# Forward pass of two transformer blocks with several mixers and gated FFNs

A Trainium2 kernel in Tile, and a series of changes to it. Each change is traced through the code, then its result is given.

Weights arrive as one tape of units: `Stream` loads each unit into a `wraw` tile, splits it into a rounded part `whi` and a remainder `wlo`, and hands units out in the fixed order of `PLAN`. `mm3` forms each product from three matmuls on these parts, accumulating in PSUM banks of one tag with eight slots. The activations `h`, `xh` and `xl` stay in SBUF for the whole kernel, while each mixer opens its own pools and closes them when it is done. Scalar and Vector read the banks out, GpSimd does masks and a few elementwise steps, and each FFN runs in two halves of eleven column blocks. The scheduler derives the waits that the data needs from tile accesses, and a tile's slot comes free only after its last accessor.

## The inputs

The reference program's inputs, by name, type and shape:

~~~text
x: float32 [1, 512, 1024]
norm_mix_g: float32 [1, 1024]
w_in: float32 [1, 1024, 5136]
b_gate: float32 [1, 2, 1024]
w_alpha_up: float32 [1, 16, 256]
b_alpha: float32 [1, 256]
gla_norm_g: float32 [1, 512]
w_branch_sb: float32 [1, 512, 1024]
w_branch_gla: float32 [1, 512, 1024]
w_out: float32 [1, 1024, 1024]
norm_ffn_g: float32 [1, 1024]
w_ffn_in: float32 [1, 1024, 5632]
conv_w: float32 [1, 3, 2816]
conv_b: float32 [1, 2816]
w_ffn_out: float32 [1, 2816, 1024]
norm_final_g: float32 [1024]
c_2: float32 [1, 1024]
ada_w_2: float32 [2, 1024, 6144]
ada_b_2: float32 [2, 6144]
ev_w_in_2: float32 [1, 1024, 1280]
ev_w_pool_2: float32 [1, 4, 128, 128]
ev_b_pool_2: float32 [1, 4, 128]
ev_pool_scale_2: float32 [1, 512]
ev_q_gain_2: float32 [1, 64]
ev_k_gain_2: float32 [1, 64]
ev_w_out_2: float32 [1, 1024, 1024]
od_w_in_2: float32 [1, 1024, 3104]
od_conv_w_2: float32 [1, 5, 1024]
od_conv_b_2: float32 [1, 1024]
od_gate_b_2: float32 [1, 32]
od_head_gain_2: float32 [1, 8, 128]
od_w_out_2: float32 [1, 1024, 1024]
ffn_w1_2: float32 [2, 1024, 2816]
ffn_w3_2: float32 [2, 1024, 2816]
ffn_w2_2: float32 [2, 2816, 1024]
~~~

## The kernel

This version passes the check below. Parts that the changes do not touch are left out, as marked.

~~~python
from contextlib import ExitStack
import numpy as np
import concourse.bass as bass
import concourse.tile as tile
from concourse import mybir
from concourse._compat import with_exitstack
F32 = mybir.dt.float32
F32R = mybir.dt.float32r
U32 = mybir.dt.uint32
AF = mybir.ActivationFunctionType
ALU = mybir.AluOpType
AX = mybir.AxisListType
P = 128
D = 1024
T = 512
KC = D // P
TB = T // P
FF = 2816
NF = FF // P
EPS = 1e-6
NEG = -1e30
POOL_W = (2, 4, 8, 16)
HALVES = ((0, 11), (11, 22))
DEINT = np.concatenate([np.arange(0, 64, 2), np.arange(1, 64, 2)])
def _r(a, b):
    return np.arange(a, b)
def _k_major(units, key, src, layer, cols, kc=KC):
    for k in range(0, kc, 2):
        units.append(((key, k // 2), src, layer, [(kk * P, cols) for kk in (k, k + 1)]))
def _columns(units, key, src, layer, cols, kc=KC):
    units.append((key, src, layer, [(k * P, cols) for k in range(kc)]))
# ... lines 32 to 102 left out
PLAN = plan()
def _blocks(unit):
    key, src, layer, bl = unit
    for b in bl:
        yield b if len(b) == 4 else (b[0], b[1], src, layer)
WIDTHS = [sum(len(b[1]) for b in _blocks(u)) for u in PLAN]
OFFS = np.concatenate([[0], np.cumsum(WIDTHS)]).astype(int).tolist()
# ... lines 110 to 123 left out
_PC = [("norm_mix_g", 8), ("b_gate", 16), ("b_alpha", 2), ("gla_norm_g", 4), ("norm_ffn_g", 8), ("conv_w", 66),
# ... lines 125 to 131 left out
NPC = _n
def pack_params(inp):
    out = np.zeros((P, NPC), np.float32)
    for name, (c0, c) in PCOL.items():
        a = np.asarray(inp[name])
        if name in ("ev_q_gain_2", "ev_k_gain_2"):
            out[:, c0] = np.tile(a[0][DEINT], 2)
        elif name == "od_gate_b_2":
            for r, o in ((0, 0), (32, 16), (64, 8), (96, 24)):
                out[r:r + 8, c0] = a[0][o:o + 8]
        else:
            out[:, c0:c0 + c] = a.reshape(c, P).T
    return out
def constants():
# ... lines 146 to 162 left out
    c["cos"] = np.tile(np.cos(ang).T, (4, 1))
    c["sin"] = np.tile(np.sin(ang).T, (4, 1))
    ic = []
    for w in POOL_W:
        lo, hi = np.clip(t - w // 2, 0, T), np.clip(t + w - w // 2, 0, T)
        ic.append(np.tile((1.0 / (hi - lo))[None, :], (P, 1)))
# ... lines 169 to 173 left out
def chunk_mask():
    i = np.arange(P)
    m = (i[:, None] <= i[None, :]) & (i[:, None] // 64 == i[None, :] // 64)
    return np.tile(m.astype(np.uint32), (1, 4))
CONST = constants()
# ... lines 179 to 182 left out
class Stream:
    def __init__(self, nc, tape, raw, split, ahead=(4, 2)):
        self.nc, self.tape, self.raw_pool, self.pool = nc, tape, raw, split
        self.ahead = ahead
        self.raws, self.parts = {}, {}
        self.n_raw = self.n_split = self.n = 0
    def load(self, upto):
        while self.n_raw < min(upto, len(PLAN)):
            i = self.n_raw
            w = WIDTHS[i]
            t = self.raw_pool.tile([P, w], F32, name="wraw", tag="wraw")
            self.nc.sync.dma_start(
                out=t, in_=self.tape[OFFS[i] * P:(OFFS[i] + w) * P].rearrange("(p c) -> p c", p=P))
            self.raws[i] = t
            self.n_raw += 1
    def split(self, upto):
        while self.n_split < min(upto, len(PLAN)):
            i = self.n_split
            self.load(i + 1)
            raw = self.raws.pop(i)
            w = WIDTHS[i]
            hi = self.pool.tile([P, w], F32R, name="whi", tag="whi")
            lo = self.pool.tile([P, w], F32R, name="wlo", tag="wlo")
            self.nc.scalar.activation(out=hi, in_=raw, func=AF.Copy)
            self.nc.vector.tensor_tensor(out=lo, in0=raw, in1=hi.bitcast(F32), op=ALU.subtract)
            self.parts[i] = (hi, lo)
            self.n_split += 1
    def get(self, key):
        i = self.n
        assert PLAN[i][0] == key, (PLAN[i][0], key)
        self.load(i + self.ahead[0])
        self.split(i + self.ahead[1])
        self.n += 1
        return self.parts.pop(i)
@with_exitstack
def tile_two_blocks(ctx, tc, tape, xT, par, ada, cb, w_up, const, cmask, out, stop=None):
    nc = tc.nc
    V, A, G, PE = nc.vector, nc.scalar, nc.gpsimd, nc.tensor
    pers = ctx.enter_context(tc.tile_pool(name="pers", bufs=1))
    raw_p = ctx.enter_context(tc.tile_pool(name="raw", bufs=3))
    spl_p = ctx.enter_context(tc.tile_pool(name="spl", bufs=3))
    tmp = ctx.enter_context(tc.tile_pool(name="tmp", bufs=2))
    psp = ctx.enter_context(tc.tile_pool(name="ps", bufs=8, space=bass.MemoryType.PSUM))
    def bank(name="ps"):
        return psp.tile([P, T], F32, name=name, tag="ps")
    h = [pers.tile([P, T], F32, name=f"h{c}") for c in range(KC)]
    for c in range(KC):
        nc.gpsimd.dma_start(out=h[c], in_=xT[c])
    pt = pers.tile([P, NPC], F32, name="pt")
    nc.scalar.dma_start(out=pt, in_=par)
    def pc(name, i=0, n=1, rows=slice(0, P)):
        c0 = PCOL[name][0] + i
        return pt[rows, c0:c0 + n]
    def const_tile(pool, name, rows=P, tag=None):
        c0, w = COFF[name]
        t = pool.tile([rows, w], F32, name=f"c_{name}", tag=tag or f"c_{name}")
        nc.scalar.dma_start(out=t, in_=const[:rows, c0:c0 + w])
        return t
    cn = {k: const_tile(pers, k) for k in ("mean_v", "mean_h", "ident", "rot")}
    mean1, powers, epst = (pers.tile([P, n], F32, name=k) for k, n in (("mean1", 1), ("powers", TB), ("epst", 1)))
# ... lines 243 to 245 left out
    def rounded(pool, src, name):
        t = pool.tile(list(src.shape), F32R, name=f"r_{name}", tag=f"r_{name}")
        V.tensor_copy(out=t, in_=src)
        return t
    W = Stream(nc, tape, raw_p, spl_p)
    W.load(4)
    xh = [pers.tile([P, T], F32R, name=f"xh{c}") for c in range(KC)]
    xl = [pers.tile([P, T], F32R, name=f"xl{c}") for c in range(KC)]
    mod = [pers.tile([P, 48], F32, name=f"mod{l}") for l in range(2)]
    mraw = [pers.tile([P, 48], F32, name=f"mraw{l}") for l in range(2)]
    def mm3(ps, w, x, start, stop):
        PE.matmul(ps, w[0], x[0], start=start, stop=False)
        PE.matmul(ps, w[0], x[1], start=False, stop=False)
        PE.matmul(ps, w[1], x[0], start=False, stop=stop)
    def wcol(u, k, w=P, m=P):
        return u[0][:, k * w:k * w + m], u[1][:, k * w:k * w + m]
    def project(ps, u, w=P, m=P, n=KC, x=None):
        for k in range(n):
            mm3(ps, wcol(u, k, w, m), (xh[k], xl[k]) if x is None else x[k], k == 0, k == n - 1)
    def split_sb(src, hi, lo):
        A.activation(out=hi, in_=src, func=AF.Copy)
        V.tensor_tensor(out=lo, in0=src, in1=hi.bitcast(F32), op=ALU.subtract)
    def split_ps(src, hi, lo, scale=1.0):
        A.activation(out=hi, in_=src, func=AF.Copy, scale=scale)
        if scale == 1.0:
            V.tensor_tensor(out=lo, in0=src, in1=hi.bitcast(F32), op=ALU.subtract)
        else:
            V.scalar_tensor_tensor(out=lo, in0=src, scalar=scale, in1=hi.bitcast(F32), op0=ALU.mult, op1=ALU.subtract)
    def rms_scale(ps, name):
        r = tmp.tile([P, T], F32, name=name, tag="rstd")
        A.activation(out=r, in_=ps, func=AF.Ln, bias=epst[:, 0:1])
        A.activation(out=r, in_=r, func=AF.Exp, scale=-0.5)
        return r
    def sigmoid_sb(out, in_):
        A.activation(out=out, in_=in_, func=AF.Exp, scale=-1.0)
        A.activation(out=out, in_=out, func=AF.Ln, bias=1.0)
        A.activation(out=out, in_=out, func=AF.Exp, scale=-1.0)
    class SquareSum:
        def __init__(self, g=None):
            self.g, self.n, self.acc = g, 0, None
        def add(self, c):
            if c == 0:
                if self.g is None:
                    sq = tmp.tile([P, T], F32, name="sqa", tag="sqa", bufs=1)
                else:
                    sq = tmp.tile([P, T], F32, name="sqag", tag="rstd")
            else:
                sq = tmp.tile([P, T], F32, name="sq", tag="sq")
            if self.g is None:
                A.activation(out=sq, in_=h[c], func=AF.Square)
            else:
                A.activation(out=sq, in_=h[c], func=AF.Square, scale=self.g[:, c:c + 1])
            if c == 0:
                self.acc = sq
            elif c < KC - 1:
                V.tensor_tensor(out=self.acc, in0=self.acc, in1=sq, op=ALU.add)
            else:
                self.last = sq
        def mean(self, name):
            ps = bank("ps_ms")
            for tb in range(TB):
                t = slice(tb * P, tb * P + P)
                PE.matmul(ps[:, tb:tb + 1], self.acc[:, t], mean1, start=True, stop=False)
                PE.matmul(ps[:, tb:tb + 1], self.last[:, t], mean1, start=False, stop=True)
            m = tmp.tile([P, TB], F32, name=name, tag=name, bufs=1)
            V.tensor_scalar(out=m, in0=ps[:, :TB], scalar1=EPS, scalar2=None, op0=ALU.add)
            return m
        def scale(self):
            m = self.mean("msq")
            G.tensor_tensor(out=m, in0=m, in1=powers, op=ALU.pow)
            return spread_tokens(m)
    def spread_tokens(m):
        ps = bank("ps_rs")
        for tb in range(TB):
            PE.matmul(ps[:, tb * P:(tb + 1) * P], m[:, tb:tb + 1].to_broadcast([P, P]), cn["ident"],
                      start=True, stop=True)
        return ps
    def normed(rstd, gain, shift=None):
        for c in range(KC):
            t = tmp.tile([P, T], F32, name="xn", tag="xn")
            V.scalar_tensor_tensor(out=t, in0=h[c], scalar=gain[:, c:c + 1], in1=rstd, op0=ALU.mult, op1=ALU.mult)
            if shift is None:
                split_sb(t, xh[c], xl[c])
            else:
                A.activation(out=xh[c], in_=t, func=AF.Identity, bias=shift[:, c:c + 1])
                V.scalar_tensor_tensor(out=xl[c], in0=t, scalar=shift[:, c:c + 1], in1=xh[c].bitcast(F32),
                                       op0=ALU.add, op1=ALU.subtract)
    def natural(key, sink):
        pss = [bank("ps_nat") for _ in range(TB)]
        for k2 in range(KC // 2):
            u = W.get((key, k2))
            for kk in range(2):
                k = 2 * k2 + kk
                w = (u[0][:, kk * 512:(kk + 1) * 512], u[1][:, kk * 512:(kk + 1) * 512])
                for tb in range(TB):
                    s = slice(tb * P, tb * P + P)
                    mm3(pss[tb], (xh[k][:, s], xl[k][:, s]), w, k == 0, k == KC - 1)
        for tb in range(TB):
            sink(tb, pss[tb])
    def k_first(get, n=4):
        pss = [bank("ps_kf") for _ in range(n)]
        for k2 in range(KC // 2):
            u = get(k2)
            for kk in range(2):
                k = 2 * k2 + kk
                for j in range(n):
                    c = kk * 512 + j * P
                    mm3(pss[j], (u[0][:, c:c + P], u[1][:, c:c + P]), (xh[k], xl[k]), k == 0, k == KC - 1)
        return pss
    ada_q = [(l, j) for l in range(2) for j in range(48)]
    def condition(pool):
        scb = pool.tile([P, D], F32, name="scb", tag="scb", bufs=1)
        cbt = pool.tile([P, D], F32, name="cbt", tag="adaw", bufs=3)
        nc.scalar.dma_start(out=cbt, in_=cb)
        A.activation(out=scb, in_=cbt, func=AF.Silu)
        return scb
    def ada_steps(n, pool, scb):
        for _ in range(min(n, len(ada_q))):
            l, j = ada_q.pop(0)
            t = pool.tile([P, D], F32, name="adaw", tag="adaw", bufs=3)
            nc.gpsimd.dma_start(out=t, in_=ada[l, j])
            V.scalar_tensor_tensor(out=t, in0=t, scalar=1.0, in1=scb, op0=ALU.mult, op1=ALU.mult,
                                   accum_out=mraw[l][:, j:j + 1])
            if j == 47:
                V.tensor_tensor(out=mod[l], in0=mraw[l], in1=pc("ada_b_2", 48 * l, 48), op=ALU.add)
                for s in (8, 32):
                    V.tensor_scalar(out=mod[l][:, s:s + 8], in0=mod[l][:, s:s + 8], scalar1=1.0, scalar2=None,
                                    op0=ALU.add)
    def ffn(name, first, up, gated, after):
        with ExitStack() as c2:
            pool = c2.enter_context(tc.tile_pool(name=f"{name}p", bufs=2))
            big = c2.enter_context(tc.tile_pool(name=f"{name}g", bufs=1))
            scb = condition(pool) if ada_q else None
            gh = [big.tile([P, T], F32R, name=f"gh{i}") for i in range(11)]
            gl = [big.tile([P, T], F32R, name=f"gl{i}") for i in range(11)]
            for half, (i0, i1) in enumerate(HALVES):
                for i in range(i0, i1):
                    if half == 0 and i < 2:
                        if i == 0:
                            four = k_first(lambda k2: W.get((name, "first", k2)))
                        pa, pg = four[2 * i], four[2 * i + 1]
                    else:
                        pa, pg = bank("ps_a"), bank("ps_g")
                        project(pa, W.get((name, "a", i)))
                        project(pg, W.get((name, "g", i)))
                    up(pool, i, pa, pg, gh[i - i0], gl[i - i0])
                    if name != "f2":
                        ada_steps(2 if half else 3, pool, scb)
                for n in range(KC):
                    ps = bank("ps_o")
                    f = 0
                    for part, nb in enumerate((6, 5)):
                        u = W.get((name, "o", half, n, part))
                        for b in range(nb):
                            mm3(ps, wcol(u, b), (gh[f], gl[f]), f == 0, f == 10)
# ... lines 401 to 404 left out
    def add_h(n, ps):
        V.tensor_tensor(out=h[n], in0=ps, in1=h[n], op=ALU.add)
    def dump():
        for c in range(KC):
            nc.sync.dma_start(out=out[c], in_=h[c])
# ... lines 410 to 412 left out
    normed(ssum.scale(), pc("norm_mix_g", 0, 8))
    mixc = ctx.enter_context(ExitStack())
    osp = mixc.enter_context(tc.tile_pool(name="osp", bufs=1))
    oh, ol = [None] * 8, [None] * 8
    for c in range(4, 8):
        oh[c], ol[c] = osp.tile([P, T], F32R, name=f"oh{c}"), osp.tile([P, T], F32R, name=f"ol{c}")
    gla = mixc.enter_context(ExitStack())
    gp = gla.enter_context(tc.tile_pool(name="gp", bufs=1))
    g2 = gla.enter_context(tc.tile_pool(name="g2", bufs=2))
    sr = [gp.tile([P, T], F32, name=f"sr{c}") for c in range(4)]
    for c, ps in enumerate(k_first(lambda k2: W.get(("gr", k2)))):
        A.activation(out=sr[c], in_=ps, func=AF.Silu)
    gv = [gp.tile([P, 512], F32, name=f"gv{tb}") for tb in range(TB)]
    natural("gv", lambda tb, ps: A.activation(out=gv[tb], in_=ps, func=AF.Copy))
    wup = gp.tile([16, 256], F32, name="wup")
    nc.scalar.dma_start(out=wup, in_=w_up)
    scanm = const_tile(gp, "scan")
    cmk = gp.tile([P, T], U32, name="cmk")
    nc.scalar.dma_start(out=cmk, in_=cmask)
    ga = gp.tile([16, T], F32, name="ga")
    ps = bank("ps_ga")
    project(ps[:16, :], W.get("ga"), w=16, m=16)
    V.tensor_copy(out=ga, in_=ps[:16, :])
    gE = []
    for c in range(2):
        ps = bank("ps_al")
        PE.matmul(ps, wup[:, c * P:(c + 1) * P], ga, start=True, stop=True)
        a = g2.tile([P, T], F32, name="ga_a", tag="g_t1")
        e = g2.tile([P, T], F32, name="ga_e", tag="g_t2")
# ... lines 442 to 446 left out
        cum = g2.tile([P, T], F32, name="cum", tag="g_t2")
        V.tensor_tensor_scan(out=cum, data0=scanm, data1=a, initial=0.0, op0=ALU.mult, op1=ALU.add)
        eq = gp.tile([P, T], F32, name=f"eq{c}")
        ei = gp.tile([P, T], F32, name=f"ei{c}")
        ee = gp.tile([P, T], F32, name=f"ee{c}")
# ... lines 452 to 457 left out
        dec = gp.tile([P, 8], F32, name=f"dec{c}")
# ... lines 459 to 461 left out
    for c in range(2):
        ps = bank("ps_gq")
        project(ps, W.get(("gq", c)))
        t = gE[c][0]
        V.scalar_tensor_tensor(out=t, in0=ps, scalar=0.125, in1=gE[c][0], op0=ALU.mult, op1=ALU.mult)
        gq.append(t)
    for c in range(2):
        ps = bank("ps_gk")
        project(ps, W.get(("gk", c)))
        t = gE[c][1]
        V.tensor_tensor(out=t, in0=ps, in1=gE[c][1], op=ALU.mult)
# ... lines 473 to 476 left out
    sbp = mixc.enter_context(tc.tile_pool(name="sbp", bufs=1, side="right"))
    svh = [sbp.tile([P, 512], F32R, name=f"svh{tb}") for tb in range(TB)]
    svl = [sbp.tile([P, 512], F32R, name=f"svl{tb}") for tb in range(TB)]
    natural("sv", lambda tb, ps: split_ps(ps, svh[tb], svl[tb]))
    attm = [gp.tile([P, T], F32, name=f"attm{i}") for i in range(2)]
    for t in attm:
        G.memset(t, 0.0)
    for c in range(2):
# ... lines 485 to 487 left out
        kn = g2.tile([P, T], F32, name="kn", tag="kn")
        A.activation(out=kn, in_=kt, func=AF.Copy)
        st = gp.tile([P, 8, P], F32, name=f"st{c}")
        G.memset(st[:, 0, :], 0.0)
        dss = [bank("ps_ds") for _ in range(2)]
        def ds(n, rows=slice(0, P)):
            return dss[n % 2][rows, (n // 2) * P:(n // 2 + 1) * P]
        for n in (0, 2, 4, 6, 1, 3, 5):
            b, r = n // 2, 64 * (n % 2)
            for hh in range(2):
                hd = 2 * c + hh
                PE.matmul(ds(n, slice(64 * hh, 64 * hh + 64)), kn[r:r + 64, b * P + 64 * hh:b * P + 64 * hh + 64],
                          gv[b][r:r + 64, hd * P:(hd + 1) * P], start=True, stop=True)
        for n in range(7):
            if n == 0:
                V.tensor_copy(out=st[:, 1, :], in_=ds(n))
            else:
                V.scalar_tensor_tensor(out=st[:, n + 1, :], in0=st[:, n, :], scalar=gE[c][3][:, n:n + 1], in1=ds(n),
                                       op0=ALU.mult, op1=ALU.add)
        for hh in range(2):
            hd = 2 * c + hh
            r = slice(64 * hh, 64 * hh + 64)
            at = bank("ps_at")
            for b in range(TB):
                s = slice(b * P, b * P + P)
                PE.matmul(at[:, s], gki[c][r, s], gq[c][r, s], start=True, stop=True)
            am = attm[hd % 2]
            V.copy_predicated(out=am, mask=cmk, data=at)
            po = bank("ps_go")
            for b in range(TB):
                s = slice(b * P, b * P + P)
                PE.matmul(po[:, s], gv[b][:, hd * P:(hd + 1) * P], am[:, s], start=True, stop=False)
                for n in (2 * b, 2 * b + 1):
                    q = slice(64 * n, 64 * n + 64)
                    PE.matmul(po[:, q], st[r, n, :], gq[c][r, q], start=False, stop=(n % 2 == 1))
            sq = g2.tile([P, T], F32, name="gsq", tag="g_t1")
            A.activation(out=sq, in_=po, func=AF.Square)
            ms = bank("ps_gm")
            PE.matmul(ms, cn["mean_v"], sq, start=True, stop=True)
            rs = rms_scale(ms, "rs_g")
            t = g2.tile([P, T], F32, name="gout", tag="g_t2")
            V.scalar_tensor_tensor(out=t, in0=po, scalar=pc("gla_norm_g", hd), in1=rs, op0=ALU.mult, op1=ALU.mult)
            V.tensor_tensor(out=t, in0=t, in1=sr[hd], op=ALU.mult)
            split_sb(t, oh[4 + hd], ol[4 + hd])
    gla.close()
    osp2 = mixc.enter_context(tc.tile_pool(name="osp2", bufs=1))
    for c in range(4):
        oh[c], ol[c] = osp2.tile([P, T], F32R, name=f"oh{c}"), osp2.tile([P, T], F32R, name=f"ol{c}")
    stick = mixc.enter_context(ExitStack())
    sp1 = stick.enter_context(tc.tile_pool(name="sp1", bufs=1))
    sp2 = stick.enter_context(tc.tile_pool(name="sp2", bufs=2))
# ... lines 539 to 542 left out
    SBJ = ((0, 0), (512, 128), (1024, 256), (896, 384))
    BANKS = ((0, 512), (512, 512), (1024, 256))
    for pair in range(4):
        qh, ql, kh, kl = (sp2.tile([P, T], F32R, name=n, tag=n) for n in ("sqh", "sql", "skh", "skl"))
        ps = bank("ps_sq")
        project(ps, W.get(("sq", pair)))
        split_ps(ps, qh, ql, 0.125)
        ps = bank("ps_sk")
        project(ps, W.get(("sk", pair)))
        split_ps(ps, kh, kl)
        for hh in range(2):
            hd = 2 * pair + hh
            r = slice(64 * hh, 64 * hh + 64)
            z = [bank("ps_z") for _ in range(3)]
            def zp(j, a=0, b=None):
                o, t0 = SBJ[j]
                i = o // 512
                o -= i * 512
                return z[i][:, o + a:o + (T - t0 if b is None else b)]
            for j in range(4):
                t0 = SBJ[j][1]
# ... lines 564 to 566 left out
            e = sp2.tile([P, 1280], F32, name="sbe", tag="sbe")
            ph = sp2.tile([P, 1280], F32R, name="sbh", tag="sbh")
            pl = sp2.tile([P, 1280], F32R, name="sbl", tag="sbl")
# ... lines 570 to 586 left out
            split_sb(e, ph, pl)
            po = bank("ps_so")
            for j in range(4):
                o, t0 = SBJ[j]
# ... lines 591 to 597 left out
    bp = brc.enter_context(tc.tile_pool(name="bp", bufs=1))
    b2 = brc.enter_context(tc.tile_pool(name="b2", bufs=2))
    yh = [bp.tile([P, T], F32R, name=f"yh{c}") for c in range(KC)]
    yl = [bp.tile([P, T], F32R, name=f"yl{c}") for c in range(KC)]
    for n in range(KC):
        sig = []
        for j in range(2):
            ps = bank("ps_gt")
            project(ps, W.get(("gate", n, j)))
            t = b2.tile([P, T], F32, name=f"sig{j}", tag=f"sig{j}")
# ... lines 608 to 627 left out
    def up0(pool, i, pa, pg, gh, gl):
        c = pool.tile([P, T], F32, name="cv", tag="cv")
        A.activation(out=c, in_=pa, func=AF.Identity, scale=pc("conv_w", 44 + i), bias=pc("conv_b", i))
        V.scalar_tensor_tensor(out=c[:, 1:], in0=pa[:, :T - 1], scalar=pc("conv_w", 22 + i), in1=c[:, 1:],
                               op0=ALU.mult, op1=ALU.add)
        V.scalar_tensor_tensor(out=c[:, 2:], in0=pa[:, :T - 2], scalar=pc("conv_w", i), in1=c[:, 2:],
                               op0=ALU.mult, op1=ALU.add)
        A.activation(out=c, in_=c, func=AF.Gelu_apprx_tanh)
        V.tensor_tensor(out=c, in0=pg, in1=c, op=ALU.mult)
        split_sb(c, gh, gl)
    s1, s2 = SquareSum(), SquareSum(pc("norm_final_g", 0, 8))
    def after0(n):
        s1.add(n)
        s2.add(n)
# ... lines 642 to 644 left out
    t = tmp.tile([P, TB], F32, name="r1sq", tag="r1sq", bufs=1)
# ... lines 646 to 656 left out
    def gated_add(g):
        def f(n, ps):
            V.scalar_tensor_tensor(out=h[n], in0=ps, scalar=g[:, n:n + 1], in1=h[n], op0=ALU.mult, op1=ALU.add)
        return f
    ev = ctx.enter_context(ExitStack())
    e1 = ev.enter_context(tc.tile_pool(name="e1", bufs=1))
    e2 = ev.enter_context(tc.tile_pool(name="e2", bufs=2))
    ropes = ev.enter_context(ExitStack())
    ep = ropes.enter_context(tc.tile_pool(name="ep", bufs=1, side="right"))
    ep2 = ropes.enter_context(tc.tile_pool(name="ep2", bufs=2, side="right"))
    PAD = 8
    ups = []
    for g, ps in enumerate(k_first(lambda k2: W.get(("pu", k2)))):
        t = ep.tile([P, T + 2 * PAD], F32, name=f"up{g}")
# ... lines 671 to 676 left out
    def rope(ps, gain, hi, lo):
        sq = ep2.tile([P, T], F32, name="rsq", tag="rsq")
        A.activation(out=sq, in_=ps, func=AF.Square)
        ms = bank("ps_rm")
        PE.matmul(ms, cn["mean_h"], sq, start=True, stop=True)
        rs = rms_scale(ms, "rs_q")
        t = ep2.tile([P, T], F32, name="rqg", tag="rqg")
        V.scalar_tensor_tensor(out=t, in0=ps, scalar=gain, in1=rs, op0=ALU.mult, op1=ALU.mult)
        pr = bank("ps_rr")
        PE.matmul(pr, cn["rot"], t, start=True, stop=True)
        V.tensor_tensor(out=sq, in0=pr, in1=sin, op=ALU.mult)
        G.tensor_tensor(out=t, in0=t, in1=cos, op=ALU.mult)
        V.tensor_tensor(out=t, in0=t, in1=sq, op=ALU.add)
        split_sb(t, hi, lo)
    ekh, ekl = e1.tile([P, T], F32R, name="ekh"), e1.tile([P, T], F32R, name="ekl")
    ps = bank("ps_ek")
    project(ps, W.get("ek"))
    rope(ps, pc("ev_k_gain_2"), ekh, ekl)
    evh = [e1.tile([P, 2, P], F32R, name=f"evh{tb}") for tb in range(TB)]
    evl = [e1.tile([P, 2, P], F32R, name=f"evl{tb}") for tb in range(TB)]
    u = W.get("ev")
    ps = bank("ps_ev")
    for tb in range(TB):
# ... lines 700 to 708 left out
    eqh = [e1.tile([P, T], F32R, name=f"eqh{g}") for g in range(4)]
    eql = [e1.tile([P, T], F32R, name=f"eql{g}") for g in range(4)]
    for g in range(4):
        ps = bank("ps_eq")
        project(ps, W.get(("eq", g)))
        rope(ps, pc("ev_q_gain_2"), eqh[g], eql[g])
    u = W.get("wp")
    for g, w in enumerate(POOL_W):
        cur, n = ups[g], T + 2 * PAD
        step = 1
        while step < w:
            n -= step
            nx = ep2.tile([P, T + 2 * PAD], F32, name="win", tag="win")
# ... lines 722 to 725 left out
        t = ep2.tile([P, T], F32, name="pld", tag="pld")
        V.tensor_tensor(out=t, in0=cur[:, o:o + T], in1=icount[:, g * T:(g + 1) * T], op=ALU.mult)
        V.tensor_tensor(out=t, in0=t, in1=ups[g][:, PAD:PAD + T], op=ALU.subtract)
        th, tl = ep2.tile([P, T], F32R, name="pldh", tag="pldh"), ep2.tile([P, T], F32R, name="pldl", tag="pldl")
# ... lines 730 to 732 left out
        t = ep2.tile([P, T], F32, name="pld", tag="pld")
        V.tensor_scalar(out=t, in0=ps, scalar1=pc("ev_b_pool_2", g), scalar2=pc("ev_pool_scale_2", g),
                        op0=ALU.add, op1=ALU.mult)
        split_sb(t, xh[g], xl[g])
    ropes.close()
    at = ev.enter_context(ExitStack())
    a2 = at.enter_context(tc.tile_pool(name="a2", bufs=2))
    a3 = at.enter_context(tc.tile_pool(name="a3", bufs=3))
    for g in range(4):
        po = bank("ps_eo")
        for kv in range(2):
            r = slice(64 * kv, 64 * kv + 64)
            pth = [a2.tile([P, T], F32R, name=f"pth{s}", tag=f"pth{s}") for s in range(TB)]
            ptl = [a2.tile([P, T], F32R, name=f"ptl{s}", tag=f"ptl{s}") for s in range(TB)]
            ptile = []
            for tb in range(TB):
# ... lines 749 to 751 left out
                st = a3.tile([P, 4], F32, name="sst", tag="sst")
                V.tensor_reduce(out=st[:, 0:1], in_=ps, axis=AX.X, op=ALU.max)
                V.tensor_scalar(out=st[:, 1:2], in0=st[:, 0:1], scalar1=-0.125, scalar2=None, op0=ALU.mult)
                p = a3.tile([P, T], F32, name="prob", tag="prob", bufs=5)
                A.activation(out=p, in_=ps, func=AF.Exp, scale=0.125, bias=st[:, 1:2], accum_out=st[:, 2:3])
                V.reciprocal(out=st[:, 3:4], in_=st[:, 2:3])
                G.tensor_scalar(out=p, in0=p, scalar1=st[:, 3:4], scalar2=None, op0=ALU.mult)
                ptile.append(p)
            for sb in range(TB):
                pt_ps = bank("ps_pt")
                for tb in range(TB):
                    PE.transpose(pt_ps[:, tb * P:(tb + 1) * P], ptile[tb][:, sb * P:(sb + 1) * P], cn["ident"])
                split_ps(pt_ps, pth[sb], ptl[sb])
            for sb in range(TB):
                mm3(po, (evh[sb][:, kv, :], evl[sb][:, kv, :]), (pth[sb], ptl[sb]),
                    kv == 0 and sb == 0, kv == 1 and sb == TB - 1)
        split_ps(po, xh[4 + g], xl[4 + g])
    at.close()
    ssum = SquareSum()
    add = gated_add(mod[0][:, 16:24])
    for n in range(KC):
        ps = bank("ps_ew")
        project(ps, W.get(("eo", n)))
        add(n, ps)
        ssum.add(n)
    ev.close()
    if stop == "even":
        return dump()
    def up1(pool, i, pa, pg, gh, gl):
        c = pool.tile([P, T], F32, name="cv", tag="cv")
        A.activation(out=c, in_=pa, func=AF.Silu)
        V.tensor_tensor(out=c, in0=pg, in1=c, op=ALU.mult)
        split_sb(c, gh, gl)
# ... lines 785 to 787 left out
    if stop == "evenffn":
        return dump()
    normed(ssum.scale(), mod[1][:, 8:16], mod[1][:, 0:8])
    od = ctx.enter_context(ExitStack())
    o1 = od.enter_context(tc.tile_pool(name="o1", bufs=1))
    heads = od.enter_context(tc.tile_pool(name="heads", bufs=1))
    def by_head(n):
        return [heads.tile([P, T], F32R, name=f"{n}{p}", tag=f"head{n}{p}") for p in "hl"]
    ov = [None] * 8
    def values(half):
        for i in range(4):
            ov[4 * half + i] = by_head(4 * half + i)
        def sink(tb, ps):
            for i in range(4):
                hi, lo = ov[4 * half + i]
                s = slice(tb * P, tb * P + P)
                split_ps(ps[:, i * P:(i + 1) * P], hi[:, s], lo[:, s])
        natural(("ov", half), sink)
    values(0)
    gr_ = {}
    with ExitStack() as gs:
        gpool = gs.enter_context(tc.tile_pool(name="gpool", bufs=1))
        R = 40
        ps = bank("ps_og")
        project(ps[:104, :], W.get("og"), w=104, m=104)
        gi, gf, ge = (gpool.tile([R, T], F32, name=n) for n in ("gi", "gf", "ge"))
        V.tensor_scalar(out=gi, in0=ps[0:R, :], scalar1=pc("od_gate_b_2", rows=slice(0, R)), scalar2=None, op0=ALU.add)
# ... lines 815 to 820 left out
        zero = gpool.tile([R, T], F32, name="zero")
        V.memset(zero, 0.0)
        cums, mx = gpool.tile([R, T], F32, name="cums"), gpool.tile([R, T], F32, name="mx")
        V.memset(cums, 0.0)
        V.memset(mx, 0.0)
        def rev(t, d):
            return t[0:8, :] if d == 0 else t[32:40, T - 1::-1]
        for d in range(2):
            V.tensor_tensor_scan(out=rev(cums, d), data0=rev(gf, d), data1=rev(zero, d), initial=0.0,
# ... lines 830 to 836 left out
        for nm, src in (("m", mx), ("e", cums)):
            hi, lo = o1.tile([R, T], F32R, name=f"g{nm}h"), o1.tile([R, T], F32R, name=f"g{nm}l")
            split_sb(src, hi, lo)
            gr_[nm] = (hi, lo)
        cT = o1.tile([P, TB, R], F32, name="cT")
        for tb in range(TB):
            ps = bank("ps_ct")
            PE.transpose(ps[:, :R], gi[:, tb * P:(tb + 1) * P], cn["ident"][:R, :R])
            V.tensor_copy(out=cT[:, tb, :], in_=ps[:, :R])
        sel = rounded(o1, cn["ident"], "ident")
        onef = gpool.tile([P, P], F32, name="onef")
        V.memset(onef, 1.0)
        ones = o1.tile([P, P], F32R, name="ones")
        V.tensor_copy(out=ones, in_=onef)
    o2 = od.enter_context(tc.tile_pool(name="o2", bufs=2))
    values(1)
    def spread(nm, j):
        ps = bank("ps_sp")
        for i in range(2):
            PE.matmul(ps, sel[:R, j:j + 1].to_broadcast([R, P]), gr_[nm][i], start=(i == 0), stop=(i == 1))
        return ps
    OFF = (0, 512, 896, 1152)
    OFB = (0, 128, 384, 768)
    outs = {}
    for pair in range(4):
        qk = []
        for what, c in (("oq", pair), ("ok", 4 + pair)):
            ps = bank("ps_oqk")
            project(ps, W.get((what, pair)))
            t = o2.tile([P, T], F32, name="ocv", tag="ocv")
            def tap(i):
                return pc("od_conv_w_2", 8 * i + c)
            A.activation(out=t, in_=ps, func=AF.Identity, scale=tap(2), bias=pc("od_conv_b_2", c))
            for i in (0, 1, 3, 4):
                s = i - 2
                a, b = (slice(-s, T), slice(0, T + s)) if s < 0 else (slice(0, T - s), slice(s, T))
                V.scalar_tensor_tensor(out=t[:, a], in0=ps[:, b], scalar=tap(i), in1=t[:, a],
                                       op0=ALU.mult, op1=ALU.add)
            e = tmp.tile([P, T], F32, name="ocs", tag="xn")
            sigmoid_sb(e, t)
            V.scalar_tensor_tensor(out=t, in0=t, scalar=1.0 if what == "oq" else 0.125, in1=e,
                                   op0=ALU.mult, op1=ALU.mult)
            hi, lo = o2.tile([P, T], F32R, name=what + "h", tag=what + "h"), o2.tile([P, T], F32R, name=what + "l", tag=what + "l")
# ... lines 880 to 882 left out
        for hh in range(2):
            hd = 2 * pair + hh
            r = slice(64 * hh, 64 * hh + 64)
            ps = bank("ps_oo")
            project(ps, W.get(("oo", hd)))
            so = o2.tile([P, T], F32, name="so", tag="so")
            sigmoid_sb(so, ps)
            E = []
            for d in range(2):
                mb = spread("m", 32 * d + hd)
                e = o2.tile([P, 1280], F32, name=f"oE{d}", tag=f"oE{d}", bufs=1)
                for j in range(4):
                    t0, w, o = (j * P, T - j * P, OFF[j]) if d == 0 else (0, (j + 1) * P, OFB[j])
                    A.activation(out=e[:, o:o + w], in_=mb[:, t0:t0 + w], func=AF.Exp,
                                 bias=cT[:, j, 32 * d + hd:32 * d + hd + 1])
                    dg = e[:, o:o + P] if d == 0 else e[:, o + w - P:o + w]
                    G.affine_select(out=dg, in_=dg, pattern=[[1 if d == 0 else -1, P]], compare_op=ALU.is_ge,
                                    fill=0.0, base=0, channel_multiplier=-1 if d == 0 else 1)
                E.append(e)
            for j in range(4):
# ... lines 903 to 910 left out
            for d in range(2):
                wh = o2.tile([P, 1280], F32R, name="owh", tag="owh")
                wl = o2.tile([P, 1280], F32R, name="owl", tag="owl")
                split_sb(E[d], wh, wl)
                num, den = bank("ps_num"), bank("ps_den")
                order = range(4) if d == 0 else (3, 2, 1, 0)
                for i, j in enumerate(order):
                    t0, w, o = (j * P, T - j * P, OFF[j]) if d == 0 else (0, (j + 1) * P, OFB[j])
                    ws = (wh[:, o:o + w], wl[:, o:o + w])
                    mm3(num[:, t0:t0 + w], (ov[hd][0][:, j * P:(j + 1) * P], ov[hd][1][:, j * P:(j + 1) * P]), ws, i == 0, i == 3)
                    PE.matmul(den[:, t0:t0 + w], ones, ws[0], start=(i == 0), stop=False)
                    PE.matmul(den[:, t0:t0 + w], ones, ws[1], start=False, stop=(i == 3))
                em = o2.tile([P, T], F32, name="oem", tag="oem")
                A.activation(out=em, in_=spread("e", 32 * d + hd), func=AF.Exp)
                V.scalar_tensor_tensor(out=em, in0=den, scalar=-1.0, in1=em, op0=ALU.mult, op1=ALU.max)
                V.tensor_tensor(out=em, in0=den, in1=em, op=ALU.max)
# ... lines 927 to 931 left out
            sq = tmp.tile([P, T], F32, name="osq", tag="sq")
            A.activation(out=sq, in_=hs[0], func=AF.Square)
            ms = bank("ps_om")
            PE.matmul(ms, cn["mean_v"], sq, start=True, stop=True)
            rs = rms_scale(ms, "rs_o")
            V.scalar_tensor_tensor(out=sq, in0=hs[0], scalar=pc("od_head_gain_2", hd), in1=rs,
                                   op0=ALU.mult, op1=ALU.mult)
            V.tensor_tensor(out=sq, in0=sq, in1=so, op=ALU.mult)
            outs[hd] = by_head(hd)
            split_sb(sq, *outs[hd])
    ssum = SquareSum()
    add = gated_add(mod[1][:, 16:24])
    for n in range(KC):
        ps = bank("ps_ow")
        project(ps, W.get(("ow", n)), x=outs)
        add(n, ps)
        ssum.add(n)
    od.close()
    if stop == "odd":
        return dump()
    normed(ssum.scale(), mod[1][:, 32:40], mod[1][:, 24:32])
    ffn("f2", True, up1, gated_add(mod[1][:, 40:48]), lambda n: nc.sync.dma_start(out=out[n], in_=h[n]))
def layouts(inp):
    return {
        "tape": pack_tape(inp),
        "xT": np.ascontiguousarray(inp["x"][0].T.reshape(KC, P, T)),
        "par": pack_params(inp),
        "ada": np.ascontiguousarray(inp["ada_w_2"].transpose(0, 2, 1).reshape(2, 48, P, D)),
        "cb": np.ascontiguousarray(np.broadcast_to(inp["c_2"].reshape(1, D), (P, D))),
        "w_up": np.ascontiguousarray(inp["w_alpha_up"][0]),
        "const": np.concatenate(list(CONST.values()), axis=1),
        "cmask": chunk_mask(),
    }
def build(arrays, stop=None):
    import concourse.bacc as bacc
    nc = bacc.Bacc("TRN2", target_bir_lowering=False, num_devices=1)
    args = [nc.dram_tensor(f"in_{n}_dram", a.shape, mybir.dt.from_np(a.dtype), kind="ExternalInput").ap()
            for n, a in arrays.items()]
    out = nc.dram_tensor("out_0_dram", (KC, P, T), F32, kind="ExternalOutput").ap()
    with tile.TileContext(nc) as tc:
        tile_two_blocks(tc, *args, out, stop=stop)
    return nc
def kernel(**inputs):
    from concourse.bass_utils import run_bass_kernel_spmd
    arrays = layouts({k: np.asarray(v) for k, v in inputs.items()})
    nc = build(arrays)
    r = run_bass_kernel_spmd(nc, [{f"in_{n}_dram": a for n, a in arrays.items()}], core_ids=[0])
    got = r.results[0]["out_0_dram"]
    return np.ascontiguousarray(got.reshape(D, T).T)[None]
~~~

## The check

Each version is built for the chip and then run in the instruction-level simulator with its race detector on. The run must end, and the outputs must be finite and agree with the reference within bounds. A version can fail by a data race (a PSUM bank conflict among them), a semaphore race, a deadlock, NaN or inf, wrong values, a read of memory that it has not written, or a refusal by the build. The simulator fills memory that was never written with NaN and refuses most reads of bytes that still belong to an earlier tile. Tile gives a tile its slot at its first write; tiles of one tag take their slots in the order in which the code first writes them, while other ready work may be reordered; a deadlock over slots is found when the kernel is built.

## Change 1, to the kernel above

~~~diff
--- before.py
+++ after.py
@@ -222,9 +222,11 @@
     raw_p = ctx.enter_context(tc.tile_pool(name="raw", bufs=3))
     spl_p = ctx.enter_context(tc.tile_pool(name="spl", bufs=3))
     tmp = ctx.enter_context(tc.tile_pool(name="tmp", bufs=2))
-    psp = ctx.enter_context(tc.tile_pool(name="ps", bufs=8, space=bass.MemoryType.PSUM))
+    psp = ctx.enter_context(tc.tile_pool(name="ps", bufs=1, space=bass.MemoryType.PSUM))
+    ZT = {"ps_z": ("z", 5), "ps_so": ("po", 1)}
     def bank(name="ps"):
-        return psp.tile([P, T], F32, name=name, tag="ps")
+        t, b = ZT.get(name, ("ps", 2))
+        return psp.tile([P, T], F32, name=name, tag=t, bufs=b)
     h = [pers.tile([P, T], F32, name=f"h{c}") for c in range(KC)]
     for c in range(KC):
         nc.gpsimd.dma_start(out=h[c], in_=xT[c])
@@ -276,6 +278,8 @@
         A.activation(out=r, in_=ps, func=AF.Ln, bias=epst[:, 0:1])
         A.activation(out=r, in_=r, func=AF.Exp, scale=-0.5)
         return r
+    def table(name):
+        tc.keep_in_program_order(A.preload_act_table_set(name))
     def sigmoid_sb(out, in_):
         A.activation(out=out, in_=in_, func=AF.Exp, scale=-1.0)
         A.activation(out=out, in_=out, func=AF.Ln, bias=1.0)
@@ -688,6 +692,7 @@
         G.tensor_tensor(out=t, in0=t, in1=cos, op=ALU.mult)
         V.tensor_tensor(out=t, in0=t, in1=sq, op=ALU.add)
         split_sb(t, hi, lo)
+    table("natural_log_exp_and_others")
     ekh, ekl = e1.tile([P, T], F32R, name="ekh"), e1.tile([P, T], F32R, name="ekl")
     ps = bank("ps_ek")
     project(ps, W.get("ek"))
~~~

The change divides the eight PSUM banks among tags, giving `ps_z` five slots, `ps_so` one and every other `bank` two, and adds a `table` preload before the `ek` projection. Two things are to be checked: whether the two slots of tag `ps` cover all banks that `k_first` and `natural` hold open at once, and whether the preloaded set serves the activations in `rope`.

`bank` gives `ps_kf` the tag `ps` with two slots, and `k_first` calls it four times. Its loop runs `mm3(pss[j], ...)` for `j` 0 to 3 inside every `k`, and each bank is complete only at `k == KC - 1`, in the last of four units. The readers stand behind `return pss`. At `k` = 0, `pss[0]` and `pss[1]` take both slots and `pss[2]` waits.

The two started banks need unit 3. Its `whi` needs a slot of pool `spl`, which has three. They hold units 0, 1 and 2, which the matmuls of `pss[2]` and `pss[3]` have yet to read. So `pss[2]` waits for `pss[0]`, `pss[0]` for unit 3, unit 3 for unit 0, and unit 0 for `pss[2]`. `natural` also opens four banks, but the `gr` call of `k_first` comes first.

`rope` uses Square, Ln, Exp and Copy. The Trainium skill, "ScalarE: Activation LUTs", puts Ln and Exp in the preloaded set and says the back end loads a set wherever an activation needs one. The preload is harmless; the slot circle stops the build.

Verdict: it deadlocks.

Result: the version deadlocked.

~~~text
DeadlockException: Deadlock detected!
Tile whi_290 (needed by I-292, InstActivation from kernel.py::206) is waiting for a slot of tag 'whi' (without tag= or offset=, a tile's tag is its name) of pool 'spl' (bufs=3); all of that tag's slots are held by whi_226, whi_230, whi_260.
Tile wraw_318 (needed by I-319, InstDMACopy from kernel.py::194) is waiting for a slot of tag 'wraw' (without tag= or offset=, a tile's tag is its name) of pool 'raw' (bufs=3); all of that tag's slots are held by wraw_108, wraw_258, wraw_288.
Tile ps_kf_224 (needed by I-240, InstMatmult from kernel.py::259) is waiting for a slot of tag 'ps' of pool 'ps' (bufs=2); all of that tag's slots are held by ps_kf_222, ps_kf_223.
If the tiles on a line above must be live at the same time, raise bufs= for their tag or give some of them another tag.
[cut]
~~~

## Change 2, to the kernel above

~~~diff
--- before.py
+++ after.py
@@ -222,9 +222,21 @@
     raw_p = ctx.enter_context(tc.tile_pool(name="raw", bufs=3))
     spl_p = ctx.enter_context(tc.tile_pool(name="spl", bufs=3))
     tmp = ctx.enter_context(tc.tile_pool(name="tmp", bufs=2))
-    psp = ctx.enter_context(tc.tile_pool(name="ps", bufs=8, space=bass.MemoryType.PSUM))
-    def bank(name="ps"):
-        return psp.tile([P, T], F32, name=name, tag="ps")
+    psum = {}
+    def banks(**kinds):
+        if psum:
+            psum.pop("stack").close()
+            psum.clear()
+        st = ExitStack()
+        psum["stack"] = st
+        psum["pool"] = st.enter_context(tc.tile_pool(name="ps", bufs=1, space=bass.MemoryType.PSUM))
+        psum["kinds"] = kinds
+        assert sum(kinds.values()) <= 8
+    def bank(name, kind="p"):
+        kind = kind if kind in psum["kinds"] else "p"
+        return psum["pool"].tile([P, T], F32, name=name, tag=kind, bufs=psum["kinds"][kind])
+    ctx.callback(lambda: psum.pop("stack").close())
+    banks(p=4, g=4)
     h = [pers.tile([P, T], F32, name=f"h{c}") for c in range(KC)]
     for c in range(KC):
         nc.gpsimd.dma_start(out=h[c], in_=xT[c])
@@ -276,6 +288,8 @@
         A.activation(out=r, in_=ps, func=AF.Ln, bias=epst[:, 0:1])
         A.activation(out=r, in_=r, func=AF.Exp, scale=-0.5)
         return r
+    def table(name):
+        tc.keep_in_program_order(A.preload_act_table_set(name))
     def sigmoid_sb(out, in_):
         A.activation(out=out, in_=in_, func=AF.Exp, scale=-1.0)
         A.activation(out=out, in_=out, func=AF.Ln, bias=1.0)
@@ -302,7 +316,7 @@
             else:
                 self.last = sq
         def mean(self, name):
-            ps = bank("ps_ms")
+            ps = bank("ps_ms", "g")
             for tb in range(TB):
                 t = slice(tb * P, tb * P + P)
                 PE.matmul(ps[:, tb:tb + 1], self.acc[:, t], mean1, start=True, stop=False)
@@ -489,7 +503,7 @@
         A.activation(out=kn, in_=kt, func=AF.Copy)
         st = gp.tile([P, 8, P], F32, name=f"st{c}")
         G.memset(st[:, 0, :], 0.0)
-        dss = [bank("ps_ds") for _ in range(2)]
+        dss = [bank("ps_ds", "g") for _ in range(2)]
         def ds(n, rows=slice(0, P)):
             return dss[n % 2][rows, (n // 2) * P:(n // 2 + 1) * P]
         for n in (0, 2, 4, 6, 1, 3, 5):
@@ -507,13 +521,13 @@
         for hh in range(2):
             hd = 2 * c + hh
             r = slice(64 * hh, 64 * hh + 64)
-            at = bank("ps_at")
+            at = bank("ps_at", "g")
             for b in range(TB):
                 s = slice(b * P, b * P + P)
                 PE.matmul(at[:, s], gki[c][r, s], gq[c][r, s], start=True, stop=True)
             am = attm[hd % 2]
             V.copy_predicated(out=am, mask=cmk, data=at)
-            po = bank("ps_go")
+            po = bank("ps_go", "g")
             for b in range(TB):
                 s = slice(b * P, b * P + P)
                 PE.matmul(po[:, s], gv[b][:, hd * P:(hd + 1) * P], am[:, s], start=True, stop=False)
@@ -522,7 +536,7 @@
                     PE.matmul(po[:, q], st[r, n, :], gq[c][r, q], start=False, stop=(n % 2 == 1))
             sq = g2.tile([P, T], F32, name="gsq", tag="g_t1")
             A.activation(out=sq, in_=po, func=AF.Square)
-            ms = bank("ps_gm")
+            ms = bank("ps_gm", "g")
             PE.matmul(ms, cn["mean_v"], sq, start=True, stop=True)
             rs = rms_scale(ms, "rs_g")
             t = g2.tile([P, T], F32, name="gout", tag="g_t2")
@@ -758,7 +772,7 @@
                 G.tensor_scalar(out=p, in0=p, scalar1=st[:, 3:4], scalar2=None, op0=ALU.mult)
                 ptile.append(p)
             for sb in range(TB):
-                pt_ps = bank("ps_pt")
+                pt_ps = bank("ps_pt", "t")
                 for tb in range(TB):
                     PE.transpose(pt_ps[:, tb * P:(tb + 1) * P], ptile[tb][:, sb * P:(sb + 1) * P], cn["ident"])
                 split_ps(pt_ps, pth[sb], ptl[sb])
@@ -767,6 +781,7 @@
                     kv == 0 and sb == 0, kv == 1 and sb == TB - 1)
         split_ps(po, xh[4 + g], xl[4 + g])
     at.close()
+    banks(p=8)
     ssum = SquareSum()
     add = gated_add(mod[0][:, 16:24])
     for n in range(KC):
@@ -788,6 +803,7 @@
     if stop == "evenffn":
         return dump()
     normed(ssum.scale(), mod[1][:, 8:16], mod[1][:, 0:8])
+    banks(p=5, g=3)
     od = ctx.enter_context(ExitStack())
     o1 = od.enter_context(tc.tile_pool(name="o1", bufs=1))
     heads = od.enter_context(tc.tile_pool(name="heads", bufs=1))
@@ -804,11 +820,12 @@
                 split_ps(ps[:, i * P:(i + 1) * P], hi[:, s], lo[:, s])
         natural(("ov", half), sink)
     values(0)
+    table("natural_log_exp_and_others")
     gr_ = {}
     with ExitStack() as gs:
         gpool = gs.enter_context(tc.tile_pool(name="gpool", bufs=1))
         R = 40
-        ps = bank("ps_og")
+        ps = bank("ps_og", "g")
         project(ps[:104, :], W.get("og"), w=104, m=104)
         gi, gf, ge = (gpool.tile([R, T], F32, name=n) for n in ("gi", "gf", "ge"))
         V.tensor_scalar(out=gi, in0=ps[0:R, :], scalar1=pc("od_gate_b_2", rows=slice(0, R)), scalar2=None, op0=ALU.add)
@@ -840,7 +857,7 @@
             gr_[nm] = (hi, lo)
         cT = o1.tile([P, TB, R], F32, name="cT")
         for tb in range(TB):
-            ps = bank("ps_ct")
+            ps = bank("ps_ct", "g")
             PE.transpose(ps[:, :R], gi[:, tb * P:(tb + 1) * P], cn["ident"][:R, :R])
             V.tensor_copy(out=cT[:, tb, :], in_=ps[:, :R])
         sel = rounded(o1, cn["ident"], "ident")
@@ -850,8 +867,9 @@
         V.tensor_copy(out=ones, in_=onef)
     o2 = od.enter_context(tc.tile_pool(name="o2", bufs=2))
     values(1)
+    banks(p=1, s=2, b=2, n=3)
     def spread(nm, j):
-        ps = bank("ps_sp")
+        ps = bank("ps_sp", "b")
         for i in range(2):
             PE.matmul(ps, sel[:R, j:j + 1].to_broadcast([R, P]), gr_[nm][i], start=(i == 0), stop=(i == 1))
         return ps
~~~

The change replaces the single PSUM tag with pools that `banks` closes and reopens by phase, sorts tiles into kinds, and adds a `table` preload after `values(0)`. Two things are to be checked: whether every bank of a closed pool has had its last access before its bytes are reused, and whether one slot of `p` suffices for `num`, `den` and the later `k_first`.

`split_ps(po, xh[4 + g], xl[4 + g])` precedes `banks(p=8)`, `normed` has read its `ps_rs` bank before `banks(p=5, g=3)`, and the `sink` of `values(1)` precedes `banks(p=1, s=2, b=2, n=3)`. A release depends on all accessors of its tile, so reused bytes wait for them. This place holds.

In the last layout `bank("ps_num")` and `bank("ps_den")` name no kind, so both get tag `p`, one slot. At `i` = 0 the `mm3` on `num` takes it, and `PE.matmul(den[:, t0:t0 + w], ones, ws[0], ...)` must wait. No line from there to the two `em` lines reads `num`. Those lines build `em`, the normaliser that `num` is kept for, from `den`. So `num` holds the slot until `em` exists, `em` needs `den`, and `den` needs the slot: two live banks, one slot.

The `k_first` in `ffn("f2", ...)` asks for four banks of `p`, a second fault. It stands behind all heads of the odd block, so `den` is met first.

Verdict: it deadlocks.

Result: the version deadlocked.

~~~text
DeadlockException: Deadlock detected!
Tile whi_10795 (needed by I-10797, InstActivation from kernel.py::206) is waiting for a slot of tag 'whi' (without tag= or offset=, a tile's tag is its name) of pool 'spl' (bufs=3); all of that tag's slots are held by whi_10411, whi_10580, whi_10749.
Tile wraw_10839 (needed by I-10840, InstDMACopy from kernel.py::194) is waiting for a slot of tag 'wraw' (without tag= or offset=, a tile's tag is its name) of pool 'raw' (bufs=3); all of that tag's slots are held by wraw_10578, wraw_10747, wraw_10793.
Tile ps_den_10496 (needed by I-10500, InstMatmult from kernel.py::939) is waiting for a slot of tag 'p' of pool 'ps' (bufs=1); all of that tag's slots are held by ps_num_10495.
[cut]
~~~

## Change 3, to the kernel above

~~~diff
--- before.py
+++ after.py
@@ -276,6 +276,8 @@
         A.activation(out=r, in_=ps, func=AF.Ln, bias=epst[:, 0:1])
         A.activation(out=r, in_=r, func=AF.Exp, scale=-0.5)
         return r
+    def table(name):
+        tc.keep_in_program_order(A.preload_act_table_set(name))
     def sigmoid_sb(out, in_):
         A.activation(out=out, in_=in_, func=AF.Exp, scale=-1.0)
         A.activation(out=out, in_=out, func=AF.Ln, bias=1.0)
@@ -421,7 +423,10 @@
     g2 = gla.enter_context(tc.tile_pool(name="g2", bufs=2))
     sr = [gp.tile([P, T], F32, name=f"sr{c}") for c in range(4)]
     for c, ps in enumerate(k_first(lambda k2: W.get(("gr", k2)))):
-        A.activation(out=sr[c], in_=ps, func=AF.Silu)
+        if c == 0:
+            table("natural_log_exp_and_others")
+        sigmoid_sb(sr[c], ps)
+        V.tensor_tensor(out=sr[c], in0=ps, in1=sr[c], op=ALU.mult)
     gv = [gp.tile([P, 512], F32, name=f"gv{tb}") for tb in range(TB)]
     natural("gv", lambda tb, ps: A.activation(out=gv[tb], in_=ps, func=AF.Copy))
     wup = gp.tile([16, 256], F32, name="wup")
@@ -688,6 +693,7 @@
         G.tensor_tensor(out=t, in0=t, in1=cos, op=ALU.mult)
         V.tensor_tensor(out=t, in0=t, in1=sq, op=ALU.add)
         split_sb(t, hi, lo)
+    table("natural_log_exp_and_others")
     ekh, ekl = e1.tile([P, T], F32R, name="ekh"), e1.tile([P, T], F32R, name="ekl")
     ps = bank("ps_ek")
     project(ps, W.get("ek"))
@@ -804,6 +810,7 @@
                 split_ps(ps[:, i * P:(i + 1) * P], hi[:, s], lo[:, s])
         natural(("ov", half), sink)
     values(0)
+    table("natural_log_exp_and_others")
     gr_ = {}
     with ExitStack() as gs:
         gpool = gs.enter_context(tc.tile_pool(name="gpool", bufs=1))
~~~

The change computes `sr[c]` as `ps` times `sigmoid_sb` of `ps` instead of with the Silu activation, and preloads the `natural_log_exp_and_others` table at three points. Two things are to be checked: whether each `k_first` bank stays intact until the final multiply has read it, and whether every activation after a preload runs with a table set that contains its function.

`k_first` opens four of the eight slots of tag `ps`. Per `c`, the first Exp in `sigmoid_sb(sr[c], ps)` reads the bank; the Ln and the second Exp work in place on `sr[c]`. Then `V.tensor_tensor(out=sr[c], in0=ps, in1=sr[c], op=ALU.mult)` reads the bank again, with one PSUM and one SBUF input. A slot is released after all accessors of its tile, here both readers. `natural("gv", ...)` opens four more banks, eight in all, and any later bank that gets one of these slots waits for the multiply. The multiply needs nothing behind it, so no circle forms.

The first preload precedes Exp, Ln and Exp, the second the Ln and Exp in `rope`, the third those of the odd block. The Trainium skill, "ScalarE: Activation LUTs", lists both functions in `natural_log_exp_and_others`, has Copy and Identity in every set, and says the back end puts a load before every activation that needs one. Silu in `up1` and the Gelu in `up0` therefore get their own sets.

Verdict: it passes the check.

Result: the version passed the check.

## Change 4, to the kernel above

~~~diff
--- before.py
+++ after.py
@@ -285,10 +285,8 @@
             self.g, self.n, self.acc = g, 0, None
         def add(self, c):
             if c == 0:
-                if self.g is None:
-                    sq = tmp.tile([P, T], F32, name="sqa", tag="sqa", bufs=1)
-                else:
-                    sq = tmp.tile([P, T], F32, name="sqag", tag="rstd")
+                tag = "sqa" if self.g is None else "sqag"
+                sq = tmp.tile([P, T], F32, name=tag, tag=tag, bufs=1)
             else:
                 sq = tmp.tile([P, T], F32, name="sq", tag="sq")
             if self.g is None:
@@ -488,7 +486,6 @@
         kn = g2.tile([P, T], F32, name="kn", tag="kn")
         A.activation(out=kn, in_=kt, func=AF.Copy)
         st = gp.tile([P, 8, P], F32, name=f"st{c}")
-        G.memset(st[:, 0, :], 0.0)
         dss = [bank("ps_ds") for _ in range(2)]
         def ds(n, rows=slice(0, P)):
             return dss[n % 2][rows, (n // 2) * P:(n // 2 + 1) * P]
~~~

The change gives the gained `SquareSum` accumulator its own single-slot tag `sqag` instead of a slot of `rstd`, and removes the memset of `st[:, 0, :]`. Two things are to be checked: whether the `sqa` and `sqag` slots each hold their sum until `mean` has read it, and whether `st[r, 0, :]` is written before the `po` matmuls read it.

`add` writes the accumulator at `c` = 0, adds to it in place for `c` 1 to 6, and keeps `c` = 7 apart as `self.last` under tag `sq`. The matmuls in `mean` read `self.acc`. A single slot is released only after all of these, so the `add(0)` of a later sum waits for them. `s1` and `s2` run side by side in `after0`, but one uses `sqa` and the other `sqag`. This place holds.

`st` is a [P, 8, P] tile named `st{c}`, alone under its tag in `gp`. `V.tensor_copy(out=st[:, 1, :], in_=ds(n))` fills slice 1 at `n` = 0, and the `scalar_tensor_tensor` with `out=st[:, n + 1, :]` fills slices 2 to 7 for `n` 1 to 6. Slice 0 has no writer.

With `b` = 0 the loop `for n in (2 * b, 2 * b + 1)` starts at 0, so `PE.matmul(po[:, q], st[r, n, :], gq[c][r, q], ...)` reads 64 partitions of 128 columns that nothing wrote. On a chip, stale bytes would enter the first 64 columns of `po`.

Verdict: it reads memory that it has not written, or goes out of bounds.

Result: the version read memory that it had not written, or went out of bounds.

~~~text
RuntimeError: Attempt to read data for sbuf tensor st0_847 (id: 160) accessed memory that's uninitialized
~~~
